# A change to a kernel

A Trainium2 kernel in raw Bass. Each change is traced through the code before it is run; then its result is given, and at the end why.

## The inputs

From the reference program:

~~~python
D_MODEL = 1024
BATCH = 1
SEQ = 1024
DEPTH = 1
MIX_WIDTH = D_MODEL
ATT_WIDTH = MIX_WIDTH // 2
POOL_WIDTH = MIX_WIDTH - ATT_WIDTH
HEAD_DIM = 64
N_Q_HEADS = ATT_WIDTH // HEAD_DIM
N_KV_HEADS = 2
Q_PER_KV = N_Q_HEADS // N_KV_HEADS
KV_WIDTH = N_KV_HEADS * HEAD_DIM
Q_BLOCK = 128
GRID_W = 64
AXIS_ROPE_DIM = HEAD_DIM // 2
ROPE_THETA = 10000.0
POOL_WINDOWS = (2, 4, 8, 16)
N_POOL_GROUPS = len(POOL_WINDOWS)
POOL_GROUP_DIM = POOL_WIDTH // N_POOL_GROUPS
IN_PROJ_WIDTH = ATT_WIDTH + 2 * KV_WIDTH + POOL_WIDTH
D_FF = 2816
CONV_W = 3
N_MOD = 6
EPS = 1e-6
CTX_LEN = 256
W_CONV = 512
W_FNO = 512
N_FGROUPS = 4
N_HEADS = 8
W_ATTN = N_HEADS * HEAD_DIM
WIN_H = 8
WIN_W = 16
Q_BLOCK_W = 16
K_BLOCK_W = 2 * WIN_W
N_BRANCH = 3
NEG_INF = -1e30
D_IN = 4 * W_CONV + 2 * W_FNO + 4 * W_ATTN + N_BRANCH * D_MODEL
KV_LO = 4 * W_CONV + 2 * W_FNO + W_ATTN
KV_HI = KV_LO + 2 * W_ATTN
_drawn_inputs = setup_inputs
def setup_inputs(seed=0):
    out = dict(first_inputs(seed))
    for name, value in second_inputs(seed + 1).items():
        if name != "x":
            out[name + "_2"] = value
    return out
def setup_inputs(seed=0):
    import zlib
    import numpy as np
    out = dict(_drawn_inputs(seed))
    spreads = {}
    factors = {'b_ada': 5.099,
     'norm1_g': 8.0,
     'q_norm_g': 8.0,
     'k_norm_g': 8.0,
     'pool_scale': 2.876,
     'norm2_g': 8.0,
     'conv_b': 8.0,
     'ctx_2': 6.136,
     'c_ctx_2': 2.859,
     'norm_g_2': 3.98,
     'b_ada_2': 8.0,
     'b_in_2': 8.0,
     'b_conv_2': 64.0,
     'rpb_2': 200.0}
    for name, (base, spread) in spreads.items():
        noise = np.random.default_rng([zlib.crc32(name.encode()), seed]).standard_normal(out[name].shape)
        drawn = base * np.exp(spread * noise) if base else spread * noise
        out[name] = __import__('jax').numpy.asarray(drawn.astype(out[name].dtype))
    for name, factor in factors.items():
        out[name] = (out[name] * factor).astype(out[name].dtype)
    return out
~~~

## The kernel

This version passes the check below. Parts that the changes do not touch are left out, as marked.

~~~python
import math
from contextlib import ExitStack, contextmanager
import numpy as np
import concourse.bass as bass
from concourse import mybir
F32 = mybir.dt.float32
F32R = mybir.dt.float32r
ACT = mybir.ActivationFunctionType
ALU = mybir.AluOpType
AX = mybir.AxisListType
P = 128
D = 1024
T = 1024
KD = D // P
TT = T // P
HALF = 512
QT = 256
HD = 64
# ... lines 19 to 22 left out
POOL_W = (2, 4, 8, 16)
# ... lines 24 to 28 left out
NB = GRID // QW
# ... lines 30 to 39 left out
HALVES = (slice(0, HALF), slice(HALF, T))
def norm_step(q, h):
    return 1 if q == 0 else 2 * q + h
# ... lines 43 to 49 left out
IN_ORDER = ("k", "p0", "q0", "p1", "m0", "q1", "p2", "m1", "q2", "p3", "m2", "q3", "m3", "v")
MIX_AT = [IN_ORDER.index(f"m{g}") for g in range(4)]
POOL_AT = [IN_ORDER.index(f"p{g}") for g in range(4)]
TURN_AT = [IN_ORDER.index(name) for name in ("k", "q0", "q1", "q2", "q3")]
# ... lines 54 to 59 stand in the diff
_n = N_OUT1 + KD
for _g in GROUPS:
    N_UP.append(_n)
    N_DOWN.append(_n + 2 * _g)
# ... lines 64 to 71 left out
_VECS = [("b_ada", 48), ("norm1_g", 8), ("pool_scale", 4), ("norm2_g", 8), ("conv_w", 132), ("conv_b", 44),
         ("b_ada_2", 24), ("norm_g_2", 8), ("b_in_2", 64), ("w_conv_2", 12), ("b_conv_2", 4), ("final_g_2", 8),
# ... lines 74 to 78 left out
_CONSTS = [("ident", 128), ("headmean", 128), ("rot", 128), ("headsel", 2), ("one", 1), ("eps", 1), ("zero", 1), ("edge", 64)]
# ... lines 80 to 85 left out
        self.eng, self.sem, self.done, self.before = eng, sem, 0, 0
# ... lines 87 to 98 left out
        self.before, self.done = 0, first + count * each
def build(nc, A, out):
    ctx = ExitStack()
    with ctx:
# ... lines 103 to 105 left out
        def sem(name):
            return ctx.enter_context(nc.semaphore(name))
# ... lines 108 to 119 left out
        EX = [at(f"EX{s}", kb, [P, T]) for s, kb in enumerate((64, 68, 16, 20))]
# ... lines 121 to 130 left out
        ADA2 = [at(f"ADA2{s}", kb, [P, 2, D]) for s, kb in enumerate((8, 152))]
# ... lines 132 to 147 left out
        BIAS = [at(f"BIAS{half}", 4.5 * half, [P, 3, NLOC]) for half in range(2)]
# ... lines 149 to 151 left out
        EX2 = [at(f"EX2{s}", kb, [P, NKEY]) for s, kb in enumerate((112, 114.5, 29.5, 135))]
# ... lines 153 to 171 left out
        S = at("S", 0, [P, KD, T])
        SL = at("SL", 0, [P, KD, T], F32R)
        SH = at("SH", 96, [P, KD, T], F32R)
        XT2 = at("XT2", 32, [P, KD, T])
# ... lines 176 to 179 left out
        C2D = [at(f"C2D{v}", 152 + 4 * v, [P, D]) for v in range(2)]
        ADA4 = [at(f"ADA4{s}", 32 + 16 * s, [P, 4, D]) for s in range(2)]
        WH = [at(f"WH{s}", 168 + 4 * s, [P, KD, P], F32R) for s in range(2)]
        WL = [at(f"WL{s}", 176 + 4 * s, [P, KD, P], F32R) for s in range(2)]
# ... lines 184 to 189 stand in the diff
        CON = at("CON", 200 + 1.5625, [P, NCONST])
        small = 200 + 1.5625 + 1.8125
        MOD1 = at("MOD1", small, [P, 48])
        MOD2 = at("MOD2", small + 0.1875, [P, 24, 2])
# ... lines 194 to 197 left out
        RS = at("RS", small + 0.625, [P, TT])
# ... lines 199 to 205 left out
        SUM = at("SUM", small + 1.46875, [P, 8])
# ... lines 207 to 209 left out
        def vec(name, j=0, w=1):
            c = VCOL[name] + j
            return VEC[:, c:c + w] if isinstance(j, int) else VEC[:, bass.ds(c, w)]
        def con(name, w, j=0):
            return CON[:, CCOL[name] + j:CCOL[name] + j + w]
        ident, one, eps, zero = con("ident", P), con("one", 1), con("eps", 1), con("zero", 1)
        acc = ctx.enter_context(nc.psum_tensor("acc", [P, 2, T], F32))
        turn = ctx.enter_context(nc.psum_tensor("turn", [P, T], F32))
        bank6 = ctx.enter_context(nc.psum_tensor("bank6", [P, HALF], F32))
        bank7 = ctx.enter_context(nc.psum_tensor("bank7", [P, HALF], F32))
        turns = [turn[:, 0:HALF], turn[:, HALF:], bank7[:, :]]
# ... lines 221 to 231 left out
        sd_ready, rs_ready, rb_done = sem("sd_ready"), sem("rs_ready"), sem("rb_done")
# ... lines 233 to 260 left out
            sem("pv2_done"), sem("o2_ready"))
        cbh_ready, cbl_ready = sem("cbh_ready"), sem("cbl_ready")
        dft_in, fold_ready, chan_done, vw_ready, seq_done, sb_ready, y_ready, brh_ready = (
            sem("dft_in"), sem("fold_ready"), sem("chan_done"), sem("vw_ready"), sem("seq_done"), sem("sb_ready"),
# ... lines 265 to 270 stand in the diff
            return slice(k, k + 1) if isinstance(k, int) else bass.ds(k, 1)
        def column(x, c):
            x = x[:, :, :].rearrange("p t h -> p (t h)")
            return x[:, c:c + 1] if isinstance(c, int) else x[:, bass.ds(c, 1)]
        block = ctx.enter_context(nc.Block())
        @block.sync
        def _(sp):
            def load_w(n, slot, name, index, k, first=False):
                if not first:
                    sp.wait_ge(w_split, n - 1)
                sp.dma_start(WF[slot][:, 0:k, :], A[name][index, :, :].rearrange("p (k n) -> p k n", n=P)
                             if isinstance(index, int) else
                             A[name][bass.ds(index, 1), :, :].rearrange("a p (k n) -> (a p) k n", n=P)
# ... lines 284 to 344 left out
            for g, gk in enumerate(GROUPS):
                for s in range(2):
                    load_w(N_UP[g] + s, s, "w8", w8 + s, KD)
                if g == 0:
                    sp.wait_ge(acc_done, N_OUT1 + KD)
                    for v, c in enumerate((C1D, *C2D)):
# ... lines 351 to 382 left out
            def load_bias(it, i):
                head, half = i // 2, i % 2
# ... lines 385 to 388 left out
                sp.dma_start(BIAS[half][:, :, :], src[:, 3 * half:3 * half + 3, :]).then_inc(bias_in[half], 16)
# ... lines 390 to 422 left out
                load_w(N_OUT2 + s, s, "w8", w8 + s, KD)
            sp.wait_ge(acc_done, N_OUT2 - 1)
            sp.dma_start(XT2[:, :, :], out.rearrange("k p t -> p k t")).then_inc(x_back, 16)
            with sp.Fori(1, 4) as it:
# ... lines 427 to 434 stand in the diff
        def _(pool):
            steps = Steps(pool, pool_step)
            def split_w(n, slot, k, first=False):
                pool.wait_ge(w_in[slot], (n - slot) * 8 + 16)
# ... lines 439 to 441 left out
                pool.tensor_tensor(h[:, 0:FEW], f[:, 0:FEW], zero.to_broadcast([P, FEW]), ALU.add).then_inc(w_hi, 1)
                pool.tensor_scalar(h[:, FEW:k * P], f[:, FEW:k * P], 1.0, 1.0, ALU.mult, ALU.mult).then_inc(w_hi, 1)
# ... lines 444 to 449 left out
            def stack_queries(it, s, step, done=None):
# ... lines 451 to 454 left out
                else:
# ... lines 456 to 460 left out
                    pool.tensor_tensor(dst, QL[64 * b:64 * b + 64, :, :],
                                       zero[64 * b:64 * b + 64, :].unsqueeze(2).to_broadcast([HD, 4, P]), ALU.add
                                       ).then_inc(qst_pool, 1)
                    pool.wait_ge(qst_pool, it * 4 + (2 * s + b + 1))
            def normalise(it, u):
                pool.wait_ge(rc_ready, it * 16 + (u + 1))
                x, r = EX[u % 4], RC[:, u % 4:u % 4 + 1]
                pool.tensor_tensor(x[:, 0:FEW], x[:, 0:FEW], r.to_broadcast([P, FEW]), ALU.mult).then_inc(exn_ready, 1)
                pool.tensor_scalar(x[:, FEW:], x[:, FEW:], r, 1.0, ALU.mult, ALU.mult).then_inc(exn_ready, 1)
# ... lines 470 to 496 left out
            for g, gk in enumerate(GROUPS):
# ... lines 498 to 503 left out
            def normalise2(u0, u):
                pool.wait_ge(rc_ready, u0 + (64 + u + 1))
                x, r = EX2[u % 4], RC[:, u % 2:u % 2 + 1]
                pool.tensor_tensor(x[:, 0:FEW], x[:, 0:FEW], r.to_broadcast([P, FEW]), ALU.mult).then_inc(exn2_ready, 1)
                pool.tensor_scalar(x[:, FEW:], x[:, FEW:], r, 1.0, ALU.mult, ALU.mult).then_inc(exn2_ready, 1)
# ... lines 509 to 517 left out
            with pool.Fori(0, 3) as it:
                attend2(it, False)
            attend2(3, True)
            for n0, count, k1 in ((N_F + 2, 3, KD), (N_GF, 16, 4), (N_A, 8, KD), (N_GA, 8, 4), (N_OUT2, 4, KD)):
# ... lines 522 to 527 stand in the diff
                for k in range(k_n):
                    for w, x in ((WH, HCH), (WH, HCL), (WL, HCH)):
                        mm = pe.matmul(context[:, 0:CTX], w[slot][:, k, :], x[:, k, :],
                                       start=(k == 0 and w is WH and x is HCH), stop=(k == k_n - 1 and w is WL))
# ... lines 532 to 557 left out
            def halves_pair(n, q, context=None):
# ... lines 559 to 562 left out
                def products(k, s, h, w, x):
                    return pe.matmul(acc[:, s, HALVES[h]], w[s][:, k, :], x[:, k, HALVES[h]],
# ... lines 565 to 594 left out
            def gemm_by_halves(n, slot, hi, lo, k_n, q):
                pe.wait_ge(w_split, n + 1)
                pe.wait_ge(acc_read, n - 1)
                for h in range(2):
                    for k in range(k_n):
                        for w, x in ((WH, hi), (WH, lo), (WL, hi)):
                            mm = pe.matmul(acc[:, slot, HALVES[h]], w[slot][:, k, :], x[:, k, HALVES[h]],
                                           start=(k == 0 and w is WH and x is hi), stop=(k == k_n - 1 and w is WL))
                        if k == k_n - 1:
                            mm.then_inc(half_done if h == 0 else acc_done, 1)
                        if h == 1 and k == 3:
# ... lines 606 to 611 stand in the diff
                    pe.wait_ge(acc_read, n - 1)
                if context is not None:
                    context_gemm(context, slot, k_n)
# ... lines 615 to 625 left out
            def stats(q, sums, h=None):
                pe.wait_ge(sq_summed, norm_step(q, h))
                for t in token_tiles(h):
                    mm = pe.matmul(bank6[:, t:t + 1], sums[:, P * t:P * t + P], one, start=True, stop=True)
                mm.then_inc(stat_done, 1)
            def spread_rs(q, h=None):
                pe.wait_ge(rs_ready, norm_step(q, h))
# ... lines 633 to 638 stand in the diff
            def rotate(m):
                n = TURN_AT[m]
                pe.wait_ge(sqh_ready, m + 1)
                if m == 0:
# ... lines 643 to 650 left out
                for c in range(2):
                    mm = pe.matmul(turn[:, HALF * c:HALF * c + HALF], con("rot", P), EV[n % 2][:, HALF * c:HALF * c + HALF],
# ... lines 653 to 656 left out
            for c in range(2):
                mm = pe.matmul(turn[:, HALF * c:HALF * c + HALF], con("headmean", P), CV[0][:, HALF * c:HALF * c + HALF],
# ... lines 659 to 691 left out
            for t in range(TT):
                mm = pe.transpose(turn[:, P * t:P * t + P], VN[:, P * t:P * t + P], ident)
# ... lines 694 to 708 left out
            def attend(it, last):
# ... lines 710 to 720 left out
                for u in range(16):
# ... lines 722 to 725 left out
                    for h in range(2):
                        q = 2 * u + h
                        pe.wait_ge(ptl_ready, now + (h if q >= 2 else h + 1))
                        for k in range(4 * h, 4 * h + 4):
                            mm = pe.transpose(turns[q % 3][:, P * (k % 4):P * (k % 4) + P], EX[u % 4][:, P * k:P * k + P], ident)
# ... lines 731 to 749 left out
            def first_out_tile():
# ... lines 751 to 755 left out
                for h in range(2):
                    order = (4, 5, 6, 7, 0, 1, 2, 3)
                    for k in order:
# ... lines 759 to 761 left out
                        for w, x in ((WH, MH), (WH, ML), (WL, MH)):
                            mm = pe.matmul(acc[:, 0, HALVES[h]], w[0][:, k, :], x[:, k, HALVES[h]],
# ... lines 764 to 778 left out
            for g, gk in enumerate(GROUPS):
# ... lines 780 to 815 left out
            def scores2(it, u):
                j, half, c = u // 8 % 2, u // 4 % 2, u % NB
# ... lines 818 to 832 left out
            def piece(n, slot, ks):
                if 0 in ks:
                    pe.wait_ge(w_split, n + 1)
                for k in ks:
                    for w, x in ((WH, HH), (WH, HL), (WL, HH)):
                        for c in range(2):
                            mm = pe.matmul(turn[:, HALF * c:HALF * c + HALF], w[slot][:, k, :],
# ... lines 840 to 843 left out
            def next_pair(it, u):
                n = it * 4 + (N_ATT2 + 4)
                if u == 1:
                    pe.wait_ge(vtok2_ready, it * 4 + 4)
                    pe.wait_ge(w_split, n + 1)
                    context_gemm(turn, 0)
# ... lines 850 to 857 left out
                elif u == 8:
                    pe.wait_ge(acc_read, n + 2)
                    pe.wait_ge(w_split, n + 3)
                    context_gemm(turn, 0)
# ... lines 862 to 872 left out
            def turn_first(it, u):
# ... lines 874 to 876 left out
                for k in range(4):
                    mm = pe.transpose(bank6[:, P * k:P * k + P], EX2[u % 4][:, P * k:P * k + P], ident)
                mm.then_inc(pt2_done, 1)
            def turn_last(it, u, bank, context=None):
                if bank is bank7:
# ... lines 882 to 884 left out
                mm = pe.transpose(bank[:, 0:P], EX2[u % 4][:, HALF:NKEY], ident)
# ... lines 886 to 888 left out
            def values2(it, u):
                j, half, c = u // 8, u // 4 % 2, u % NB
# ... lines 891 to 895 left out
                for k in range(NKEY // P):
                    kc = 4 * c + half + k if k < 3 else 4 * NB + k - 3
                    mm = pe.matmul(bank7[0:HD, P:2 * P], VTOK2[:, j, kc, :], PT2[u % 2][:, P * k:P * k + P],
                                   start=(k == 0), stop=(k == NKEY // P - 1))
                mm.then_inc(pv2_done, 1)
            def attend2(it, last):
                for u in range(16):
# ... lines 903 to 905 left out
                    if last and u > 0:
                        if u == 1:
                            pe.wait_ge(vtok2_ready, it * 4 + 4)
                        turn_last(it, u, turn)
# ... lines 910 to 915 left out
                    if u == 0:
# ... lines 917 to 919 left out
                        turn_last(it, u, bank7, context=1)
                    elif not last and u < 15:
                        next_pair(it, u)
                        turn_last(it, u, bank7, context=0 if u == 12 else None)
                    elif not last:
                        piece(it * 4 + (N_ATT2 + 7), 1, (6,))
                        turn_last(it, u, bank7)
# ... lines 927 to 931 left out
            halves_pair(N_ATT2, 2, context=bank7)
# ... lines 933 to 948 left out
            def channels(it):
# ... lines 950 to 952 left out
                for i, c in enumerate((COS_C, COS_C, SIN_C, SIN_C)):
                    for t in range(2):
                        pe.matmul(turn[:, QT * i + P * t:QT * i + P * t + P], F4[:, i, P * t:P * t + P], c, start=True, stop=True)
                pe.matmul(bank6[0:1, 0:P], FE[:, QT:QT + 1], COS_C, start=True, stop=True)
                pe.matmul(bank6[:, P:P + 1], COS_C, ALT[:, 2:3], start=True, stop=True).then_inc(chan_done, 1)
            def tokens(it):
                pe.wait_ge(vw_ready, it * 2 + 2)
                for i, bank in enumerate((bank7, bank7, bank6, bank6)):
# ... lines 961 to 987 left out
                    gemm(it * 2 + (N_A + s), s, HH, HL)
            gates(N_GA, BRH, BRL, post_done, N_GA)
            pe.wait_ge(post_done, N_OUT2 - 2)
# ... lines 991 to 996 stand in the diff
            def evac_wait(n):
                act.wait_ge(acc_done, n + 1)
                if not isinstance(n, int) or n >= 2:
# ... lines 1000 to 1003 left out
            def square_half(q, h, stream):
                act.wait_ge(half_added, 2 * (q - 1) + h + 1)
                act.activation(turn[:, HALVES[h]], stream[:, KD - 1, HALVES[h]], ACT.Square).then_inc(half_squared, 1)
            def root(q, h=None):
                tiles = slice(0, TT) if h is None else slice(4 * h, 4 * h + 4)
                act.wait_ge(stat_done, norm_step(q, h))
                act.activation(SD[:, tiles], bank6[:, tiles], ACT.Sqrt, bias=eps, scale=1.0 / D).then_inc(sd_ready, 1)
# ... lines 1011 to 1014 left out
            def modulate_by_halves(q, shift):
                for h in range(2):
                    for k in range(KD):
                        act.wait_ge(xn_ready, chunk_base(q) + h * KD + k + 1)
                        act.activation(HH[:, k, HALVES[h]], XN[k % 3][:, HALVES[h]], ACT.Identity, bias=shift(k)
# ... lines 1020 to 1036 left out
            def pool_first(g):
# ... lines 1038 to 1040 left out
                act.activation(PLH[:, :], UP[:, PAD:PAD + T], ACT.Copy).then_inc(plh_ready, 1)
            def stack_keys(kv):
                for b in range(2):
                    act.activation(KSH[64 * b:64 * b + 64, kv, :], KN[64 * kv:64 * kv + 64, :], ACT.Copy).then_inc(kst_act, 1)
            for n in range(N_OUT1 - 1):
# ... lines 1046 to 1050 left out
                if n == MIX_AT[3]:
                    act.activation(MH[:, KD - 1, :], src, ACT.Copy, scale=vec("pool_scale", 3)).then_inc(mixh_ready, 1)
                elif n in POOLS:
                    act.activation(EV[slot][:, :], src, ACT.Copy).then_inc(acc_read, 1)
                elif n in MIXES:
                    g = MIXES[n]
                    act.activation(EV[slot][:, :], src, ACT.Copy, scale=vec("pool_scale", g)).then_inc(acc_read, 1)
                    act.wait_ge(acc_read, n + 1)
                    act.activation(MH[:, 4 + g, :], EV[slot][:, :], ACT.Copy).then_inc(mixh_ready, 1)
                else:
# ... lines 1061 to 1064 left out
                    act.activation(EV[slot][:, :], src, ACT.Copy, scale=vec("k_norm_g" if n == 0 else "q_norm_g")
# ... lines 1066 to 1068 left out
                    act.activation(SUM[:, 7:8], eps, ACT.Copy).then_inc(sqh_ready, 1)
                    if m == 0:
                        act.wait_ge(kms_done, 1)
                        act.activation(CV[1][:, :], turn[:, :], ACT.Sqrt, bias=eps).then_inc(ksd_ready, 1)
# ... lines 1073 to 1075 left out
            act.activation(QSD[:, :, :], bank6[:, 64:64 + TT * NQ].rearrange("p (t h) -> p t h", h=NQ), ACT.Sqrt, bias=eps,
                           scale=1.0 / HD).then_inc(qsd_ready, 1)
            def stack_queries(it, s, steps_now=(0, 1, 2)):
                m = 2 * it + s
                if 0 in steps_now:
# ... lines 1081 to 1083 left out
                    act.activation(QH[:, :, :], QN[:, :, span(it * 256 + 128 * s)], ACT.Copy).then_inc(qh_ready, 1)
                for step in steps_now:
# ... lines 1086 to 1091 left out
                    act.activation(dst, QH[64 * b:64 * b + 64, :, :].bitcast(F32), ACT.Copy).then_inc(qst_act, 1)
            def exponents(it, u):
                act.wait_ge(nb_ready, it * 16 + (u + 1))
                act.activation(EX[u % 4][:, :], acc[:, u % 2, :], ACT.Exp, bias=NBI[:, u % 2:u % 2 + 1],
                               scale=-1.0, accum_out=SUM[:, u % 2:u % 2 + 1]).then_inc(exp_done, 1)
            def attend(it, last):
                for u in range(16):
# ... lines 1099 to 1102 left out
                    for h in range(2):
                        act.wait_ge(pt_done, it * 32 + (2 * u + h + 1))
                        act.activation(PTH[:, 4 * h:4 * h + 4, u % 4, :],
                                       turns[(2 * u + h) % 3].rearrange("p (k q) -> p k q", q=P), ACT.Copy
# ... lines 1107 to 1113 left out
                    if u in (8, 9, 11) and not last:
                        stack_queries(it, 2, ((8, 9, 11).index(u),))
                other_parts(it, 3)
                branch_first(it, 1)
            def other_parts(it, b):
                act.wait_ge(pv_done, it * 8 + (2 * b + 4))
                act.wait_ge(o_ready, it * 4 + (b + 1))
                act.activation(OTMP[0:64, :], bank6[64:128, :], ACT.Copy).then_inc(otmp_ready, 1)
            def branch_first(it, s):
                act.wait_ge(o_ready, it * 4 + (2 * s + 3))
                act.activation(MH[:, 0:4, span(it * 256 + 128 * s)], OT[:, :, :], ACT.Copy).then_inc(mh_ready, 1)
# ... lines 1125 to 1131 left out
            act.activation(VN[:, :], acc[:, 1, :], ACT.Copy).then_inc(acc_read, 1)
            act.wait_ge(vt_done, 1)
            vt = turn[:, :].rearrange("p (a d) -> p a d", d=HD)
            vdst = VTOK[:, :, :, :].rearrange("p t v d -> p (t v) d")
            act.activation(vdst[:, :, 0:HD], vt, ACT.Copy).then_inc(vh_ready, 1)
# ... lines 1137 to 1158 left out
            def gated_chunk(g, it):
                f0 = sum(GROUPS[:g])
                for s in range(2):
# ... lines 1162 to 1165 left out
                    act.activation(EV[s][:, :], acc[:, s, :], ACT.Copy).then_inc(act_step, 1)
# ... lines 1167 to 1170 left out
                act.activation(EV[0][:, :], CV[0][:, :], ACT.Silu).then_inc(silu_done, 1)
                act.wait_ge(gated, it * 3 + (3 * f0 + 3))
                act.activation(GH[:, block_of(it), :], CV[0][:, :], ACT.Copy).then_inc(gh_ready, 1)
            for g, gk in enumerate(GROUPS):
# ... lines 1175 to 1178 left out
                if g == 2:
                    act.wait_ge(cstat_done, 1)
                    act.activation(SD2[:, :], bank6[:, 16:18], ACT.Sqrt, bias=eps, scale=1.0 / D).then_inc(csd_ready, 1)
                with act.Fori(1, gk) as it:
                    gated_chunk(g, it)
                if g == 2:
# ... lines 1185 to 1189 left out
                    act.activation(HCH[:, :, :], CX[:, :, :], ACT.Copy).then_inc(hch_ready, 1)
# ... lines 1191 to 1215 left out
            def keys_high(j, b):
                src = K2[HD * j:HD * j + HD, :]
                act.activation(K2H[HD * b:HD * b + HD, j, :], src[:, 0:T], ACT.Copy)
                act.activation(KC2H[HD * b:HD * b + HD, j, :], src[:, T:], ACT.Copy).then_inc(k2_hi, 1)
            def queries_high(j):
                act.activation(Q2S[0:HD, j, :], Q2[HD * j:HD * j + HD, :], ACT.Copy).then_inc(q2_hi, 1)
            def values_by_key(p, j):
                if isinstance(p, int) and j == 0:
                    act.wait_ge(pt2_done, 1)
                act.activation(VTOK2[:, j, NCH - 2:, :], bank7[:, 3 * P:].rearrange("p (c d) -> p c d", d=HD), ACT.Copy
                               ).then_inc(vtok2_ready, 1)
                act.wait_ge(vt2_done, p * 2 + (j + 1))
                act.activation(VTOK2[:, j, 0:NCH - 2, :], turn[:, :].rearrange("p (c d) -> p c d", d=HD), ACT.Copy
                               ).then_inc(vtok2_ready, 1)
            def turned_first(it, u):
# ... lines 1231 to 1233 left out
                act.activation(PT2[u % 2][:, 0:HALF], bank6[:, :], ACT.Copy).then_inc(pt2_ready, 1)
            def turned_last(it, u, bank):
                act.wait_ge(pt2_done, it * 32 + (2 * u + 3))
                act.activation(PT2[u % 2][:, HALF:NKEY], bank[:, 0:P], ACT.Copy).then_inc(pt2_ready, 1)
            def exponents2(it, u):
                act.wait_ge(nb2_ready, it * 16 + (u + 1))
                act.activation(EX2[u % 4][:, :], acc[:, u % 2, P:P + NKEY], ACT.Exp, bias=NBI[:, u % 2:u % 2 + 1], scale=-1.0,
# ... lines 1241 to 1243 left out
            def next_pair(it, u):
                n, p = it * 4 + (N_ATT2 + 4), it + 1
                if u == 1:
                    act.wait_ge(c2_done, p * 2 + 1)
                    act.wait_ge(k2_split, p * 4)
                    context_keys(p, turn)
                elif u == 3:
                    act.wait_ge(acc_done, n + 1)
                    act.activation(SUM[:, 2:3], eps, ACT.Copy)
                    keys(p, turn[:, :])
# ... lines 1254 to 1258 left out
                elif u == 7:
                    act.wait_ge(acc_done, n + 2)
                    act.wait_ge(q2_split, p * 2)
                    queries(p, turn)
                elif u == 8:
                    act.wait_ge(c2_done, p * 2 + 2)
                    context_values(p, turn)
# ... lines 1266 to 1268 left out
                elif u == 11:
                    act.wait_ge(acc_done, n + 3)
                    act.activation(SUM[:, 3:4], eps, ACT.Copy)
                    local_values(p, turn[:, :])
# ... lines 1273 to 1279 left out
                elif u == 15:
                    queries_high(1)
                    act.wait_ge(acc_done, n + 4)
                    branch_gate(p, turn[:, :])
            def attend2(it, last):
                for u in range(16):
                    turned_first(it, u)
                    if last and u > 0:
                        turned_last(it, u, turn)
                    if u < 14 or not last:
                        exponents2(it, u + 2)
                    if not last or u == 0:
                        turned_last(it, u, bank7)
# ... lines 1293 to 1300 left out
            context_keys(0, bank7)
# ... lines 1302 to 1325 left out
            act.activation(CBH[:, :, :], CBF[:, :, :], ACT.Copy).then_inc(cbh_ready, 1)
            def channels(it):
                act.wait_ge(chan_done, it + 1)
                act.activation(VW[:, :, :], turn[:, :].rearrange("p (c d) -> p c d", d=P), ACT.Copy).then_inc(vw_ready, 1)
                act.activation(VROW[0:1, :], bank6[0:1, 0:P], ACT.Copy)
                act.activation(ALT[:, 3:4], bank6[:, P:P + 1], ACT.Copy).then_inc(vw_ready, 1)
            def tokens(it):
                act.wait_ge(seq_done, it + 1)
                act.activation(SB[:, :], bank6[:, :], ACT.Copy).then_inc(sb_ready, 1)
                act.wait_ge(y_ready, it * 2 + 3)
                act.activation(BRH[:, block_of(it), :], CV[1][:, :], ACT.Copy).then_inc(brh_ready, 1)
            def project(it):
# ... lines 1338 to 1343 left out
                act.activation(EV[0][:, :], acc[:, 0, :], ACT.Identity, bias=b_in(it + 16)).then_inc(acc_read, 1)
# ... lines 1345 to 1347 left out
                act.activation(EV[1][:, :], acc[:, 1, :], ACT.Silu, bias=b_in(it + 20)).then_inc(acc_read, 1)
# ... lines 1349 to 1353 left out
            def gates(n0, b0, last=False):
                with act.Fori(0, KD) as it:
                    n = it * 2 + n0
                    evac_wait(n)
                    act.activation(EV[0][:, :], acc[:, 0, :], ACT.Sigmoid, bias=b_in(it + b0)).then_inc(acc_read, 1)
                    evac_wait(n + 1)
                    act.activation(EV[1][:, :], acc[:, 1, :], ACT.Copy).then_inc(acc_read, 1)
                    if last:
                        act.wait_ge(sums_ready, it + 1)
                        act.activation(SH[:, bass.ds(it, 1), :], S[:, bass.ds(it, 1), :], ACT.Copy).then_inc(sh_ready, 1)
            gates(N_GF, 56 - 8)
            gates(N_GC, 56)
            with act.Fori(0, 4) as it:
                n = it * 4 + N_A
                for j, (s, b0, fn) in enumerate(((0, 0, ACT.Identity), (1, 8, ACT.Identity), (0, 4, ACT.Identity),
                                                 (1, 12, ACT.Silu))):
                    evac_wait(n + j)
                    act.activation(EV[s][:, :], acc[:, s, :], fn, bias=b_in(it + b0)).then_inc(acc_read, 1)
                act.wait_ge(y_ready, it + 10)
# ... lines 1373 to 1380 stand in the diff
            def link(ins):
                steps.did(ins)
                steps.settle()
            def invert(q, h=None):
                tiles = slice(0, TT) if h is None else slice(4 * h, 4 * h + 4)
                dve.wait_ge(sd_ready, norm_step(q, h))
                dve.reciprocal(RS[:, tiles], SD[:, tiles]).then_inc(rs_ready, 1)
            def normed_chunk(q, k, scale):
                if k >= 3:
                    dve.wait_ge(hl_ready, q * KD + k - 2)
                dve.scalar_tensor_tensor(out=XN[k % 3][:, :], in0=XT[:, k, :], scalar=scale, in1=turn[:, :],
                                         op0=ALU.mult, op1=ALU.mult).then_inc(xn_ready, 1)
# ... lines 1393 to 1396 left out
            def add_half(q, h, gate, stream):
                x = stream[:, KD - 1, HALVES[h]]
                dve.scalar_tensor_tensor(out=x, in0=acc[:, 1, HALVES[h]], scalar=gate(KD - 1), in1=x, op0=ALU.mult, op1=ALU.add
                                         ).then_inc(half_added, 1)
            def sum_half(q, h):
                dve.wait_ge(half_squared, 2 * (q - 1) + h + 1)
                dve.tensor_tensor(SQS[:, HALVES[h]], SQS[:, HALVES[h]], turn[:, HALVES[h]], ALU.add).then_inc(sq_summed, 1)
# ... lines 1404 to 1409 left out
            def normed_by_halves(q, n, gate, scale, shift):
                def first(h, k):
                    if k >= 3:
                        dve.wait_ge(hl_ready, chunk_base(q) + h * KD + k - 2)
                    dve.scalar_tensor_tensor(out=XN[k % 3][:, HALVES[h]], in0=XT[:, k, HALVES[h]], scalar=scale(k),
                                             in1=turn[:, HALVES[h]], op0=ALU.mult, op1=ALU.mult).then_inc(xn_ready, 1)
                def second(h, k):
                    dve.wait_ge(hh_ready, chunk_base(q) + h * KD + k + 1)
                    dve.scalar_tensor_tensor(out=HL[:, k, HALVES[h]], in0=XN[k % 3][:, HALVES[h]], scalar=shift(k),
                                             in1=HH[:, k, HALVES[h]].bitcast(F32), op0=ALU.add, op1=ALU.subtract
                                             ).then_inc(hl_ready, 1)
                for h in range(2):
                    dve.wait_ge(rb_done, norm_step(q, h))
# ... lines 1423 to 1433 left out
            def modulation(w, cond, out):
                ins = dve.scalar_tensor_tensor(out=w, in0=w, scalar=1.0, in1=cond[:, :], op0=ALU.mult, op1=ALU.mult, accum_out=out)
# ... lines 1436 to 1451 left out
            for k in range(KD):
# ... lines 1453 to 1455 left out
                both, biases = MOD1[:, k:KD + k + 1:KD], vec("b_ada", 0, 2 * KD)[:, k:KD + k + 1:KD]
                link(dve.tensor_tensor(both, both, biases, ALU.add))
                dve.scalar_tensor_tensor(out=A1[:, k:k + 1], in0=MOD1[:, KD + k:KD + k + 1], scalar=1.0,
                                         in1=vec("norm1_g", k), op0=ALU.add, op1=ALU.mult).then_inc(mods_ready, 1)
                dve.wait_ge(mods_ready, k + 1)
                if k == 0:
                    dve.wait_ge(rb_done, 1)
# ... lines 1463 to 1471 left out
            def rope(n, m):
                dst = KN[:, :] if m == 0 else QN[:, m - 1, :]
                e = EV[n % 2]
# ... lines 1475 to 1481 left out
                steps.did(dve.tensor_tensor(ROPE1[:, :], e[:, :], COS[:, :], ALU.mult))
                dve.wait_ge(rot_done, m + 1)
                link(dve.tensor_tensor(ROPE2[:, :], turn[:, :], SIN[:, :], ALU.mult))
                if m == 0:
                    link(dve.tensor_tensor(ROPE1[:, :], ROPE1[:, :], ROPE2[:, :], ALU.add))
                    dve.tensor_tensor(dst, ROPE1[:, :], CV[1][:, :], ALU.mult).then_inc(post_done, 1)
                else:
                    dve.tensor_tensor(dst, ROPE1[:, :], ROPE2[:, :], ALU.add).then_inc(post_done, 1)
            def mix_second(n, g):
                dve.wait_ge(mixh_ready, g + 1)
                dve.tensor_tensor(ML[:, 4 + g, :], EV[n % 2][:, :], MH[:, 4 + g, :].bitcast(F32), ALU.subtract
                                  ).then_inc(post_done, 1)
            def stack_keys(kv):
                dve.wait_ge(kst_act, 2 * kv + 2)
                for b in range(2):
                    rows = slice(64 * b, 64 * b + 64)
                    dve.tensor_tensor(KSL[rows, kv, :], KN[64 * kv:64 * kv + 64, :], KSH[rows, kv, :].bitcast(F32),
                                      ALU.subtract).then_inc(kst_dve, 1)
            def windows(n, g):
# ... lines 1501 to 1504 left out
                dve.tensor_copy(UP[:, PAD:PAD + T], EV[n % 2][:, :]).then_inc(post_done, 1)
                dve.wait_ge(post_done, n + 1)
                w, half = POOL_W[g], POOL_W[g] // 2
# ... lines 1508 to 1517 left out
                steps.did(dve.tensor_tensor(win[:, PAD:PAD + 8], win[:, PAD:PAD + 8], edge[:, 0:8], ALU.mult))
                link(dve.tensor_tensor(win[:, PAD + T - 8:PAD + T], win[:, PAD + T - 8:PAD + T], edge[:, 8:16], ALU.mult))
                dve.scalar_tensor_tensor(out=UP[:, PAD:PAD + T], in0=win[:, PAD:PAD + T], scalar=1.0 / w, in1=UP[:, PAD:PAD + T],
                                         op0=ALU.mult, op1=ALU.subtract).then_inc(pooled, 1)
# ... lines 1522 to 1526 left out
            def modulation2(w, t, conds, junk):
                if t < 16:
                    link(dve.scalar_tensor_tensor(out=junk[:, :], in0=w, scalar=1.0, in1=conds[1][:, :], op0=ALU.mult, op1=ALU.mult,
# ... lines 1530 to 1610 left out
            def residual_tiles(n0, gate, q=None, arrivals=None, stream=XT, before_last=None):
                def pair(it):
                    for s in range(2):
# ... lines 1614 to 1617 left out
                        dve.scalar_tensor_tensor(out=x, in0=acc[:, s, :], scalar=gate(it * 2 + s), in1=x,
                                                 op0=ALU.mult, op1=ALU.add).then_inc(acc_read, 1)
# ... lines 1620 to 1685 left out
            def gated_chunk(g, it):
# ... lines 1687 to 1694 left out
                dve.tensor_tensor(CV[0][:, :], EV[0][:, :], CV[1][:, :], ALU.mult).then_inc(gated, 1)
# ... lines 1696 to 1748 left out
            def gather2(it, u):
                j, half, c = u // 8, u // 4 % 2, u % NB
# ... lines 1751 to 1754 left out
                grid = branch[:, HALF * half:HALF * half + HALF].rearrange("p (r c) -> p r c", c=GRID)[:, :, QW * c:QW * c + QW]
                dve.tensor_tensor(grid, bank7[0:HD, P:2 * P].rearrange("p (r c) -> p r c", c=QW), grid, ALU.mult
                                  ).then_inc(o2_ready, 1)
            def keys_low(p, j, b):
                dve.wait_ge(k2_hi, p * 4 + (2 * j + b + 1))
                src, rows, hi = K2[HD * j:HD * j + HD, :], slice(HD * b, HD * b + HD), slice(HD * b, HD * b + HD)
# ... lines 1761 to 1804 left out
            def fold(it):
                n, u = it * 2 + N_F, EV[0]
# ... lines 1807 to 1821 left out
            def unfold(it):
                dve.wait_ge(sb_ready, it + 1)
                y = CV[0]
                dve.tensor_tensor(y[:, 0:HALF].rearrange("p (m a) -> p a m", a=2), bank7[:, :].rearrange("p (a m) -> p a m", a=2),
                                  SB[:, :].rearrange("p (a m) -> p a m", a=2), ALU.subtract)
                dve.tensor_tensor(y[:, HALF + 1:T:2], bank7[:, HALF - 1:QT - 1:-1], SB[:, HALF - 1:QT - 1:-1], ALU.add)
                dve.tensor_tensor(y[:, HALF + 2:T:2], bank7[:, QT - 1:0:-1], SB[:, QT - 1:0:-1], ALU.add).then_inc(y_ready, 1)
# ... lines 1829 to 1832 left out
                dve.tensor_tensor(CV[1][:, :], y[:, :], EV[1][:, :], ALU.mult).then_inc(y_ready, 1)
# ... lines 1834 to 1842 left out
            with dve.Fori(0, KD) as it:
                dve.wait_ge(acc_read, it * 2 + (N_GF + 2))
                dve.tensor_tensor(S[:, bass.ds(it, 1), :], EV[0][:, :], EV[1][:, :], ALU.mult).then_inc(post_done, 2)
            def gates(n0, last=False):
                with steps.loop(KD, 1) as it:
                    s = S[:, bass.ds(it, 1), :]
                    dve.wait_ge(acc_read, it * 2 + (n0 + 2))
                    link(dve.tensor_tensor(CV[0][:, :], EV[0][:, :], EV[1][:, :], ALU.mult))
# ... lines 1851 to 1860 left out
            with steps.loop(4, 5) as it:
                n = it * 4 + N_A
                dve.wait_ge(acc_read, n + 2)
                dve.tensor_tensor(CV[1][:, :], EV[0][:, :], EV[1][:, :], ALU.mult).then_inc(post_done, 2)
                dve.wait_ge(post_done, n + 2)
                def tap(i):
                    return vec("w_conv_2", it + 4 * i)
                link(dve.tensor_scalar(CV[0][:, :], CV[1][:, :], tap(1), vec("b_conv_2", it), ALU.mult, ALU.add))
                link(dve.scalar_tensor_tensor(out=CV[0][:, 1:T], in0=CV[1][:, 0:T - 1], scalar=tap(0), in1=CV[0][:, 1:T],
                                              op0=ALU.mult, op1=ALU.add))
                link(dve.scalar_tensor_tensor(out=CV[0][:, 0:T - 1], in0=CV[1][:, 1:T], scalar=tap(2), in1=CV[0][:, 0:T - 1],
                                              op0=ALU.mult, op1=ALU.add))
                dve.wait_ge(acc_read, n + 3)
                link(dve.tensor_tensor(CV[0][:, :], CV[0][:, :], EV[0][:, :], ALU.mult))
                dve.tensor_copy(MX[:, 6:7], eps).then_inc(post_done, 1)
                dve.wait_ge(acc_read, n + 4)
                dve.tensor_tensor(CV[0][:, :], CV[0][:, :], EV[1][:, :], ALU.mult).then_inc(y_ready, 1)
# ... lines 1878 to 1883 left out
            gates(N_GA, last=True)
            dve.wait_ge(x_back, 16)
            def last_gate(k):
                return column_of(MOD2[:, :, 0], k + 16)
# ... lines 1888 to 1901 stand in the diff
    return np.ascontiguousarray(w.reshape(i // P, P, o // P, P).transpose(2, 1, 0, 3)).reshape(o // P, P, -1)
def cols_of(v):
    return np.asarray(v).reshape(-1, P).T
def layout(x):
    f = {k: np.asarray(v) for k, v in x.items()}
    vec = {
# ... lines 1908 to 1910 left out
        "w_conv_2": cols_of(f["w_conv_2"]), "b_conv_2": cols_of(f["b_conv_2"]), "final_g_2": cols_of(f["final_g_2"]),
# ... lines 1912 to 1940 left out
    con[:, CCOL["ident"]:CCOL["ident"] + P] = np.eye(P)
# ... lines 1942 to 1953 left out
    for g, w in enumerate(POOL_W):
# ... lines 1955 to 1964 left out
    for half in range(2):
        qr, kr = 8 * half + query // QW, 4 * half + key // KW
        r0 = np.clip(qr - KH // 2, 0, ROWS - KH)
        row_ok = (kr[None] >= r0[:, None]) & (kr[None] < r0[:, None] + KH)
        for kind, b in enumerate((0, 1, 3)):
# ... lines 1970 to 1974 left out
            bias[:, :, 3 * half + kind] = np.where(ok[None], f["rpb_2"][0][:, dr, dc], np.float32(NEG))
# ... lines 1976 to 1985 left out
    return {
        "ctxT": np.ascontiguousarray(f["ctx_2"][0].T).reshape(KD, P, CTX), "bias": bias, "dft": dft, "w4": w4,
        "xT": np.ascontiguousarray(f["x"][0].T).reshape(KD, P, T),
        "vecs": np.ascontiguousarray(np.concatenate([vec[n] for n, _ in _VECS], axis=1)),
# ... lines 1990 to 2004 left out
~~~

## The check

Each version is built for the chip and then run in the instruction-level simulator with its race detector on. The run must end, and the outputs must be finite and agree with the reference within bounds. A version can fail by a data race, a semaphore race, a deadlock, NaN or inf, wrong values, a read of memory that it has not written, or a refusal by the build. The simulator fills memory that was never written with NaN and refuses most reads of bytes that still belong to an earlier tile.

## Change 1, to the kernel above

~~~diff
--- before.py
+++ after.py
@@ -54,6 +54,8 @@
 MIXES, POOLS = {n: g for g, n in enumerate(MIX_AT)}, {n: g for g, n in enumerate(POOL_AT)}
 TURNS = {n: m for m, n in enumerate(TURN_AT)}
 ADA_LATE, ADA_FFN, PER_CHUNK = list(range(16, 40)), [*range(40, 48), *range(60, 72)], 5
+LAST_BY = (((0, 1, 2, 3, 7), (6, 5, 4)), ((0, 1, 2, 3, 4, 7), (6, 5)))
+LAST_SENT = ((0, 1, 2, 3, 6, 7, 5, 4), (0, 1, 2, 6, 3, 4, 5, 7))
 ADA2_AT = {0: 3, 3: 3, 5: 3, 7: 3}
 ADA2_BEHIND = {7: 3, 8: 4, 9: 5}
 N_UP, N_DOWN = [], []
@@ -184,6 +186,7 @@
         EV = [at(f"EV{s}", 184 + 4 * s, [P, T]) for s in range(2)]
         CV = [at(f"CV{s}", 192 + 4 * s, [P, T]) for s in range(2)]
         XN = (CV[0], CV[1], EV[0])
+        RSS = EV[0]
         KSH = at("KSH", 184, [P, NKV, T], F32R)
         KSL = at("KSL", 192, [P, NKV, T], F32R)
         VEC = at("VEC", 200, [P, NVEC])
@@ -265,6 +268,7 @@
             sem("y_ready"), sem("brh_ready"))
         sums_ready, sh_ready = sem("sums_ready"), sem("sh_ready")
         out_ready, out_sent = sem("out_ready"), sem("out_sent")
+        row_done, spread_read, scaled, out_more = sem("row_done"), sem("spread_read"), sem("scaled"), sem("out_more")
         def span(t):
             return slice(t, t + P) if isinstance(t, int) else bass.ds(t, P)
         def block_of(k):
@@ -427,8 +431,12 @@
                 for s in range(2):
                     load_w(it * 2 + (N_OUT2 + s), s, "w8", it * 2 + (w8 + s), KD)
             for h, half in enumerate(HALVES):
-                for k in range(KD):
-                    sp.wait_ge(out_ready, h * KD + k + 1)
+                for k in LAST_SENT[h]:
+                    mine, other = LAST_BY[h]
+                    if k in mine:
+                        sp.wait_ge(out_ready, h * len(LAST_BY[0][0]) + mine.index(k) + 1)
+                    else:
+                        sp.wait_ge(out_more, h * len(LAST_BY[0][1]) + other.index(k) + 1)
                     sp.dma_start(out[k][:, half], XT2[:, k, half]).then_inc(out_sent, 16)
             sp.wait_ge(out_sent, 32 * KD)
         @block.gpsimd
@@ -522,6 +530,11 @@
                 with pool.Fori(0, count) as it:
                     split_w(it * 2 + n0, 0, KD)
                     split_w(it * 2 + (n0 + 1), 1, k1)
+            for h, half in enumerate(HALVES):
+                pool.wait_ge(spread_read, h + 1)
+                for i, k in enumerate(LAST_BY[h][1]):
+                    pool.wait_ge(scaled, i + 1)
+                    pool.tensor_tensor(XT2[:, k, half], XT2[:, k, half], RSS[:, half], ALU.mult).then_inc(out_more, 1)
         @block.tensor
         def _(pe):
             def context_gemm(context, slot, k_n=KD):
@@ -606,6 +619,8 @@
                             stats(q, SQS, 0)
                         if h == 1 and k == 5:
                             spread_rs(q, 0)
+                            if q == 3:
+                                spread_again(0)
             def gemm(n, slot, hi, lo, k_n=KD, context=None, last_chunk=None):
                 pe.wait_ge(w_split, n + 1)
                 if not isinstance(n, int) or n >= 2:
@@ -633,6 +648,12 @@
                 for t in token_tiles(h):
                     mm = pe.transpose(turn[:, P * t:P * t + P], RS[:, t:t + 1].to_broadcast([P, P]), ident)
                 mm.then_inc(rb_done, 1)
+            def spread_again(h):
+                if h == 1:
+                    pe.wait_ge(spread_read, 1)
+                for t in range(4):
+                    mm = pe.transpose(bank7[:, P * t:P * t + P], RS[:, 4 * h + t:4 * h + t + 1].to_broadcast([P, P]), ident)
+                mm.then_inc(row_done, 1)
             pe.wait_ge(consts_in, 32)
             stats(0, SQ1[:, 0, :])
             spread_rs(0)
@@ -991,6 +1012,7 @@
             residual_tiles(3, N_OUT2, SH, SL, KD, True, last_chunk=N_OUT2)
             stats(3, SQS, 1)
             spread_rs(3, 1)
+            spread_again(1)
         @block.scalar
         def _(act):
             steps = Steps(act, act_step)
@@ -1373,8 +1395,18 @@
                 act.activation(BRH[:, bass.ds(it, 1), :], CV[0][:, :], ACT.Copy).then_inc(brh_ready, 1)
             gates(N_GA, 40, last=True)
             squares(3, N_OUT2, XT2)
+            def spread_copy(h):
+                act.wait_ge(row_done, h + 1)
+                act.activation(RSS[:, HALVES[h]], bank7[:, :], ACT.Copy).then_inc(spread_read, 1)
+            def scale_last(k, columns):
+                act.activation(XT2[:, k, columns], XT2[:, k, columns], ACT.Copy, scale=vec("final_g_2", k)).then_inc(scaled, 1)
+            spread_copy(0)
+            scale_last(6, slice(0, T))
             square_half(3, 1, XT2)
+            scale_last(5, slice(0, T))
+            scale_last(4, HALVES[0])
             root(3, 1)
+            spread_copy(1)
         @block.vector
         def _(dve):
             steps = Steps(dve, dve_step)
@@ -1888,14 +1920,14 @@
             residual_tiles(N_OUT2, last_gate, 3, stream=XT2)
             for h, half in enumerate(HALVES):
                 dve.wait_ge(rb_done, norm_step(3, h))
-                for k in range(KD):
+                for i, k in enumerate(LAST_BY[h][0]):
                     dve.scalar_tensor_tensor(out=XT2[:, k, half], in0=XT2[:, k, half], scalar=vec("final_g_2", k),
                                              in1=turn[:, half], op0=ALU.mult, op1=ALU.mult).then_inc(out_ready, 1)
-                    if h == 0 and k == 0:
+                    if h == 0 and i == 1:
                         second_half(3, N_OUT2 + KD - 1, last_gate, XT2)
-                    if h == 0 and k == 2:
+                    if h == 0 and i == 2:
                         sum_half(3, 1)
-                    if h == 0 and k == 6:
+                    if h == 0 and i == 4:
                         invert(3, 1)
 def tiles_of(w):
     i, o = w.shape
~~~

### Trace

1. The diff, hunk by hunk.
- Module tables `LAST_BY` (chunks per half for Vector and Pool) and `LAST_SENT` (send order).
- `RSS = EV[0]`, an alias at 184 KiB, [P, 1024] fp32; no new space.
- Four semaphores: `row_done, spread_read, scaled, out_more`.
- sync: output DMAs wait on `out_ready` or `out_more`.
- Pool: five in-place multiplies of `XT2` by `RSS`.
- PE: `spread_again` writes `bank7` from `RS`, called in `gemm_by_halves` for q == 3 and at the end.
- ACT: `spread_copy` (bank7 to RSS) and `scale_last` (XT2 in place).
- Vector: the last loop visits fewer chunks; `second_half`, `sum_half`, `invert` move to i == 1, 2, 4.

2. Chunk coverage. Half 0: Vector 0,1,2,3,7; Pool 6,5,4: eight chunks. Half 1: Vector 0,1,2,3,4,7; Pool 6,5: eight. ACT applies `final_g_2` to chunk 6 all columns, chunk 5 all columns, chunk 4 columns 0:512. Could chunk 4 half 1 get the gain twice or never? Vector's `scalar_tensor_tensor` gives it `vec("final_g_2", k)` once, and ACT's `HALVES[0]` leaves it alone. Pool's chunks get gain from ACT and 1/rms from RSS. Every output is x times gain times 1/rms once.

3. Sync counts. Half 0, k in mine: `out_ready` 1..5; half 1: `5 + index + 1`, giving 6..11, and Vector issues 5 + 6 = 11 increments. `out_more`: half 0 base 0, k=6→1, 5→2, 4→3; half 1 base `len(LAST_BY[0][1])` = 3, 6→4, 5→5. Pool issues 3 + 2 = 5 in that order. Both `LAST_SENT` rows are permutations of 0..7, so 16 DMAs times 16 = 256 = `32 * KD`. The counts agree. Each semaphore has one producing engine; the Trainium skill on GPSIMD says an instruction completes when all eight cores are done and each core takes instructions in turn, so increment 2 cannot stand for multiply 1.

4. The PE into `bank7`. `spread_again(0)` comes after `spread_rs(3, 0)`, which waited `rs_ready` at norm_step(3,0) = 6, so RS[:, 0:4] is written. Four fp32 transposes at 128 columns fill 2 KiB, one bank. Earlier readers of `bank7`: the printed ones are Vector's `unfold` and ACT and Vector in the attention part. Those Vector reads lie before the instructions that raise `post_done`, and PE waits `post_done` at N_OUT2 - 2 before the last tiles; ACT's reads feed Vector work that precedes these too. Printed lines show no later user of the bank. `spread_again(1)` overwrites the bank: does ACT still read it? `pe.wait_ge(spread_read, 1)` follows ACT's first copy, which closes it. RS[:, 4:8] is covered by `spread_rs(3, 1)` waiting `rs_ready` 7. ACT waits `row_done` 1, then 2, each on the last of four transposes; matmuls complete in program order per the skill's tensor page. There is no same-bank overlap of engines.

5. `RSS` over EV[0]. ACT writes columns 0:512 after `row_done` 1. Prior users: ACT's sigmoid output in `gates`, read by Vector in `link(dve.tensor_tensor(CV[0]..., EV[0]..., EV[1]...))`. The link waits for that read, and Vector's `reciprocal` for q = 3 comes later; `rs_ready` → PE → `row_done` → ACT orders it. Could the left-out `squares` use EV[0] as scratch? Any such Vector sums precede the half-0 `sq_summed` on which `stats` waits, and so precede `row_done`. XN[2] is not used by the last norm. Pool reads half 0 after `spread_read` 1 and half 1 after 2; the second copy writes columns 512:1024, disjoint from the first half's reads. WL ends at 184 KiB, so weight splits do not touch it.

6. `scale_last` in place on XT2. Chunk 6 was written by Vector's residual; ACT squared chunks 0 to 6 within `squares` (its lines are left out) before this, and the half-0 sum that it feeds gates `row_done`, which ACT has waited for by then. So the residual writes of 4, 5 and 6 are ordered before ACT's rewrite through `row_done` alone, since Vector's `invert(3,0)` follows them. Vector does not touch 5, 6 or chunk 4 half 0 afterwards. Chunk 4 half 1 on Vector is disjoint from ACT's columns. Pool: i = 0,1,2 wait `scaled` 1,2,3, matching ACT's order 6, 5, 4; for half 1 the waits 1 and 2 are already passed and name 6 and 5 correctly.

7. Does the moved Vector work cycle? Vector half 0: chunks 0 and 1, then `second_half`, which needs PE's last tile. PE in that tile at h == 1, k == 5 waits `rs_ready` 6, already posted; `spread_again(0)` has no wait. ACT: `spread_copy(0)` needs `row_done` 1 from PE, free; chunk 6 scaled; `square_half(3,1)` waits `half_added` 2*2+1+1 = 6 from `second_half`. Vector at i == 2 waits `half_squared` 6, posted by ACT. PE `stats(3,1)` waits `sq_summed` 7, posted by `sum_half`. ACT scales 5 and 4 with no waits, then `root(3,1)`. Vector at i == 4, the last of five trips, waits `sd_ready` 7, posted. Then `rs_ready` 7, `spread_rs(3,1)`, `spread_again(1)` with `spread_read` 1 long posted, then ACT's second copy and Pool. No cycle.

8. Is turn's bank shared while these overlap? ACT's `square_half(3,1)` writes turn 512:1024 while Vector reads turn 0:512: different 2 KiB banks. PE's write of turn half 1 follows `rs_ready` 7, after Vector's `sum_half` read.

9. Chunk 7 on Vector: half 0 is scaled at i == 4, half 1 in the second trip. Is its residual sum complete before? `half_added` → ACT square → `half_squared` → Vector's wait covers each half's add, so the same-engine read after write is fenced by a semaphore.

10. Legality. Pool's operands are `XT2` and `RSS`, both SBUF, fp32, full partitions; PSUM, which GpSimd cannot touch, is read only by ACT and Vector. ACT's Copy with a [P,1] scale is an allowed pointer operand. `spread_again` is defined before its call runs. The four added semaphores count against the 256 on the core, of which some are reserved; the total cannot be formed from printed lines.

11. Weighing. No step yields a fault. The riskiest new access is ACT writing EV[0] as RSS and then Pool reading it; `act.wait_ge(row_done, h + 1)` and `pool.wait_ge(spread_read, h + 1)` close it. The remaining doubt lies in the left-out bodies of `squares` and `residual_tiles`. The forecast is that the version passes.

Verdict before the run: it passes the check (chance of passing: 88 in 100).

### Result

The version passed the check.

## Why change 1 passed

A near version failed with a data race:

~~~text
PsumBankConflict: PSUM bank conflict (core 0): Activation READ(turn) and the earlier DVE READ(turn) both use PSUM bank 4, partitions 0-31, and nothing orders them: the earlier instruction is DVE instruction #1234 and engine Activation is only synchronized with DVE instructions through #1232.
[cut]
~~~

From that version to this one:

~~~diff
--- before.py
+++ after.py
@@ -269,5 +269,5 @@
         sums_ready, sh_ready = sem("sums_ready"), sem("sh_ready")
         out_ready, out_sent = sem("out_ready"), sem("out_sent")
-        spread_read, scaled, out_more = sem("spread_read"), sem("scaled"), sem("out_more")
+        row_done, spread_read, scaled, out_more = sem("row_done"), sem("spread_read"), sem("scaled"), sem("out_more")
         def span(t):
             return slice(t, t + P) if isinstance(t, int) else bass.ds(t, P)
@@ -620,4 +620,6 @@
                         if h == 1 and k == 5:
                             spread_rs(q, 0)
+                            if q == 3:
+                                spread_again(0)
             def gemm(n, slot, hi, lo, k_n=KD, context=None, last_chunk=None):
                 pe.wait_ge(w_split, n + 1)
@@ -647,4 +649,10 @@
                     mm = pe.transpose(turn[:, P * t:P * t + P], RS[:, t:t + 1].to_broadcast([P, P]), ident)
                 mm.then_inc(rb_done, 1)
+            def spread_again(h):
+                if h == 1:
+                    pe.wait_ge(spread_read, 1)
+                for t in range(4):
+                    mm = pe.transpose(bank7[:, P * t:P * t + P], RS[:, 4 * h + t:4 * h + t + 1].to_broadcast([P, P]), ident)
+                mm.then_inc(row_done, 1)
             pe.wait_ge(consts_in, 32)
             stats(0, SQ1[:, 0, :])
@@ -1005,4 +1013,5 @@
             stats(3, SQS, 1)
             spread_rs(3, 1)
+            spread_again(1)
         @block.scalar
         def _(act):
@@ -1388,6 +1397,6 @@
             squares(3, N_OUT2, XT2)
             def spread_copy(h):
-                act.wait_ge(rb_done, norm_step(3, h))
-                act.activation(RSS[:, HALVES[h]], turn[:, HALVES[h]], ACT.Copy).then_inc(spread_read, 1)
+                act.wait_ge(row_done, h + 1)
+                act.activation(RSS[:, HALVES[h]], bank7[:, :], ACT.Copy).then_inc(spread_read, 1)
             def scale_last(k, columns):
                 act.activation(XT2[:, k, columns], XT2[:, k, columns], ACT.Copy, scale=vec("final_g_2", k)).then_inc(scaled, 1)
~~~

The place most likely to break is the new copy of the spread row into `RSS`. Vector's last loop reads `in1=turn[:, half]` for the same half, and the output of `spread_rs` lies in `turn`. In the near version `spread_copy` waited only `rb_done`, the same semaphore Vector waits, and read `turn[:, HALVES[h]]`. Nothing ordered the two readers. The message reports this: Activation READ(turn) and DVE READ(turn) on PSUM bank 4, partitions 0-31. The message names no line; the DVE instruction is likely one of the loop's `scalar_tensor_tensor` reads.

The passing version has PE write the row a second time, into `bank7`, by `spread_again`, and ACT reads `bank7[:, :]` after `act.wait_ge(row_done, h + 1)`. Vector keeps `turn` and ACT has another bank. The reuse of `bank7` for half 1 is held by `pe.wait_ge(spread_read, 1)`.

The deciding rule is on the skill's PSUM page and in the message: two engines must not use one bank and 32-partition quadrant at once, reads against reads included. The page reports that ScalarE-read with VectorE-read raised the error on every execute on trn2. The near version on a chip: not run.

The trace in hindsight. Step 4 decided it: it places the second spread in `bank7` and closes its reuse with `pe.wait_ge(spread_read, 1)`. Step 8 checks bank sharing in `turn`, but never names the Vector-against-ACT read that `bank7` avoids.

Step 10 holds in "PSUM, which GpSimd cannot touch, is read only by ACT and Vector". The counts hold: `out_ready` 11, `out_more` 5, `out_sent` 256, `half_added` 6, `rs_ready` 6 and 7.

Step 5 and step 6 rested on left-out lines of `squares` and the residual work; step 4 on left-out `bank7` users. The pass settles these doubts for the simulator's check.

To carry over. When a change gives a second engine a read of a PSUM result that another engine is reading, check that the two reads are ordered or in different banks, since reads against reads collide too.
